# A change to a kernel

A Trainium2 kernel in Tile. Each change is traced through the code before it is run; then its result is given, and at the end why.

## The inputs

From the reference program:

~~~python
D_MODEL = 2048
BATCH = 1
SEQ = 256
DEPTH = 1
N_BRANCH = 4
BRANCH_WIDTH = 512
GLA_HEADS = 4
GLA_DK = 64
GLA_DV = 128
GLA_LOWRANK = 16
GLA_NORMALIZER = 16.0
GLA_CHUNK = 64
LRU_WIDTH = 512
LRU_BLOCKS = 4
LRU_BLOCK_DIM = LRU_WIDTH // LRU_BLOCKS
LRU_CONV = 4
LRU_C = 8.0
NSA_HEADS = 4
NSA_DH = 128
NSA_CMP_LEN = 32
NSA_CMP_STRIDE = 16
NSA_SEL_BLOCK = 64
NSA_SEL_TOPK = 16
NSA_WINDOW = 512
NSA_QBLOCK = 128
RWKV_HEADS = 8
RWKV_DH = 64
RWKV_WIDTH = RWKV_HEADS * RWKV_DH
RWKV_W_LORA = 96
RWKV_A_LORA = 96
RWKV_G_LORA = 256
RWKV_SPLITS = (RWKV_WIDTH, RWKV_WIDTH, RWKV_WIDTH, RWKV_W_LORA, RWKV_A_LORA, RWKV_G_LORA)
RWKV_IN = sum(RWKV_SPLITS)
NUM_BUCKETS = 32
MAX_DISTANCE = 128
D_FF = 5632
FFN_CONV = 3
IN_SPLITS = (
    GLA_HEADS * GLA_DK, GLA_HEADS * GLA_DK, GLA_HEADS * GLA_DV, GLA_HEADS * GLA_DV, GLA_LOWRANK,
    LRU_WIDTH, LRU_WIDTH,
    NSA_HEADS * NSA_DH, 6 * NSA_DH, 3 * NSA_HEADS,
    RWKV_IN,
    N_BRANCH * D_MODEL,
)
NEG_BIG = 1e9
~~~

The reference program's inputs, by name, type and shape:

~~~text
x: float32 [1, 256, 2048]
rel_bias: float32 [32, 4]
attn_norm: float32 [1, 2048]
ffn_norm: float32 [1, 2048]
w_in: float32 [1, 2048, 14044]
gla_w_gk: float32 [1, 16, 256]
gla_b_gk: float32 [1, 256]
gla_out_norm: float32 [1, 128]
lru_conv_w: float32 [1, 4, 512]
lru_conv_b: float32 [1, 512]
lru_w_a: float32 [1, 4, 128, 128]
lru_b_a: float32 [1, 512]
lru_w_i: float32 [1, 4, 128, 128]
lru_b_i: float32 [1, 512]
lru_lambda: float32 [1, 512]
nsa_cmp_pos: float32 [1, 32, 128]
nsa_cmp_k1: float32 [1, 4096, 128]
nsa_cmp_k2: float32 [1, 128, 128]
nsa_cmp_v1: float32 [1, 4096, 128]
nsa_cmp_v2: float32 [1, 128, 128]
nsa_q_norm: float32 [1, 128]
nsa_k_norm: float32 [1, 128]
rwkv_mu: float32 [1, 1984]
rwkv_w0: float32 [1, 512]
rwkv_w_lora: float32 [1, 96, 512]
rwkv_a0: float32 [1, 512]
rwkv_a_lora: float32 [1, 96, 512]
rwkv_g_lora: float32 [1, 256, 512]
rwkv_k_k: float32 [1, 512]
rwkv_k_a: float32 [1, 512]
rwkv_r_k: float32 [1, 8, 64]
rwkv_ln_w: float32 [1, 512]
rwkv_ln_b: float32 [1, 512]
w_branch: float32 [1, 4, 512, 2048]
w_out: float32 [1, 2048, 2048]
ffn_up: float32 [1, 2048, 11264]
ffn_conv_w: float32 [1, 3, 11264]
ffn_conv_b: float32 [1, 11264]
ffn_down: float32 [1, 5632, 2048]
~~~

## The kernel

This version passes the check below. Parts that the changes do not touch are left out, as marked.

~~~python
import math
from contextlib import contextmanager
import numpy as np
import concourse.bacc as bacc
import concourse.bass as bass
import concourse.tile as tile
from concourse import mybir
from concourse.bass_utils import run_bass_kernel_spmd
F32 = mybir.dt.float32
F32R = mybir.dt.float32r
U8 = mybir.dt.uint8
AF = mybir.ActivationFunctionType
ALU = mybir.AluOpType
MULT, ADD, SUB = ALU.mult, ALU.add, ALU.subtract
S = 256
D = 2048
P = 128
NB = 4
DFF = 5632
NEG = -1.0e30
C1 = -0.5 * math.exp(-0.5)
OFF = {}
# ... lines 23 to 31 left out
IN_TOTAL = _o
OFF["pad"] = (IN_TOTAL, 36)
FEAT_GROUPS = (
# ... lines 35 to 47 left out
WIDE = ("r", "gv", "nv")
FFN_PARTS = ((0, 8), (8, 15), (15, 22))
FEAT_W = {n: sum(OFF[m][1] for m in ms) for n, ms in FEAT_GROUPS}
PRM = {}
# ... lines 52 to 59 left out
NPRM = _o
CST = {}
# ... lines 62 to 68 left out
NCST = _o
def _t5_bucket(n):
    n = np.maximum(n, 0)
    nf = np.maximum(n, 1).astype(np.float32)
    large = 16 + (np.log(nf / np.float32(16)) / np.float32(math.log(128 / 16)) * np.float32(16)).astype(np.int32)
    large = np.minimum(large, 31)
    return np.where(n < 16, n, large)
def _constants():
    c = np.zeros((P, NCST), np.float32)
    def put(name, a, rows=slice(0, P)):
        o, w = CST[name]
        c[rows, o:o + w] = a
    p = np.arange(P)
    put("ident", np.eye(P))
# ... lines 83 to 118 left out
def _chunks(w):
    k, n = w.shape
    b = 1024 // n
    return np.ascontiguousarray(w.reshape(k // (b * P), b, P, n).transpose(0, 2, 1, 3)).reshape(k // (b * P), P, b * n)
def _halves(w):
    return _chunks(np.concatenate([w[:, o:o + 256] for o in range(0, w.shape[1], 256)], 0))
def _wide(w):
    return _chunks(np.concatenate([w[:, o:o + 512] for o in range(0, w.shape[1], 512)], 0))
# ... lines 127 to 144 left out
    def put(name, vec):
        o, w = PRM[name]
        prm[:, o:o + w] = np.reshape(vec, (w, P)).T
# ... lines 148 to 197 left out
class Kern:
    def __init__(self, tc, A, pools):
        self.tc, self.nc, self.A = tc, tc.nc, A
        self.pools = pools
        self.nt = 0
    @contextmanager
    def at(self, band):
        tc = self.tc
        old = tc.cur_priority
        tc.cur_priority = self.bands.get(band, BAND[band])
        yield
        self.bands[band] = tc.cur_priority
        tc.cur_priority = old
    def sb(self, tag, shape, dt=F32, name=None):
        self.nt += 1
        return self.pools["m"].tile(list(shape), dt, tag=tag, bufs=BUFS[tag], name=f"{name or tag}_{self.nt}")
    def m4(self, name, a=4):
        t = self.sb("m4", [P, 1024], F32, name)
        return t.rearrange("p (a b) -> p a b", a=a)
    def ft(self, name, a=4):
        t = self.sb("ft", [P, 1024], F32, name)
        return t.rearrange("p (a b) -> p a b", a=a)
    def m2(self, name, a=2):
        t = self.sb("m2", [P, 512], F32, name)
        return t.rearrange("p (a b) -> p a b", a=a)
    def m1(self, name, a=4):
        t = self.sb("m1", [P, 256], F32, name)
        return t.rearrange("p (a b) -> p a b", a=a)
    def ps(self, name="mp"):
        self.nt += 1
        return self.pools["mp"].tile([P, 512], F32, tag="mp", name=f"{name}_{self.nt}")
    def sm(self, shape, name="sm"):
        self.nt += 1
        return self.pools["sm"].tile(list(shape), F32, tag=f"sm{self.nt}", bufs=1, name=f"{name}_{self.nt}")
    def col(self, name, j=0, n=1):
        o = PRM[name][0]
        return self.prm[:, o + j:o + j + n]
    def cst(self, name, rows=slice(0, P)):
        if name in self.plain:
            return self.plain[name]
        o, w = CST[name]
        return self.cstt[rows, o:o + w]
    def act(self, out, in_, func, scale=1.0, bias=0.0, **kw):
        return self.nc.scalar.activation(out, in_, func, bias=bias, scale=scale, **kw)
    def stt(self, out, in0, scalar, in1, op0, op1):
        return self.nc.vector.scalar_tensor_tensor(out, in0, scalar, in1, op0=op0, op1=op1)
    def tt(self, out, a, b, op, eng=None):
        return (eng or self.nc.vector).tensor_tensor(out, a, b, op=op)
    def ts(self, out, a, s1, s2, op0, op1=None, eng=None):
        if op1 is None:
            return (eng or self.nc.vector).tensor_scalar(out, a, s1, None, op0=op0)
        return (eng or self.nc.vector).tensor_scalar(out, a, s1, s2, op0=op0, op1=op1)
    def mm(self, out, lhsT, rhs, start=True, stop=True, **kw):
        return self.nc.tensor.matmul(out, lhsT, rhs, start=start, stop=stop, **kw)
    def stream(self, arr, c0, width, nblk):
        nc = self.nc
        nb, ns = 1024 // width, 512 // width
        for d in range(0, nblk, nb):
# ... lines 256 to 259 left out
            raw = self.pools["w"].tile([P, 1024], F32, tag="raw", bufs=BUFS["raw"], name=f"raw_{self.nt}")
            src = arr[c0 + d // nb]
            if self.first:
                with self.at("load"):
                    nc.sync.dma_start(raw[:, 0:512], src[:, 0:512])
                    nc.sync.dma_start(self.prm, self.A["prm"])
                self.extras.pop(0)()
                with self.at("load"):
                    nc.sync.dma_start(raw[:, 512:1024], src[:, 512:1024])
                self.first = False
            else:
                with self.at("load"):
                    nc.sync.dma_start(raw, src)
            for b in range(2):
                with self.at("split"):
                    self.nt += 1
                    wh = self.pools["w"].tile([P, 512], F32R, tag="wh", bufs=BUFS["wh"], name=f"wh_{self.nt}")
                    wl = self.pools["w"].tile([P, 512], F32R, tag="wl", bufs=BUFS["wl"], name=f"wl_{self.nt}")
                    rb = raw[:, b * 512:(b + 1) * 512]
                    nc.scalar.copy(wh, rb)
                    nc.vector.tensor_tensor(wl, rb, wh.bitcast(F32), op=SUB)
                for o in range(0, 512, width):
                    yield wh[:, o:o + width], wl[:, o:o + width]
    def acc(self):
        self.nt += 1
        t = self.pools["acc"].tile([P, 1024], F32, tag="acc", bufs=2, name=f"acc_{self.nt}")
        return t.rearrange("p (q h t) -> p q h t", q=2, h=2)
    def group_A(self, blocks, nblk, xk, cols=((0, 128), (128, 128)), tiles=None, one=False):
        ps = None
        if tiles is None:
            ps = self.acc()
            tiles = [ps[:, q] for q in range(2)]
        with self.at("big"):
            for kk in range(nblk):
                wh, wl = next(blocks)
                x = xk(kk).rearrange("p h (a i) -> p h i a", a=2)
                for q, (o, w) in enumerate(cols):
                    out = tiles[q][0:w].rearrange("p h (i a) -> p h i a", a=2)
                    m = self.mm(out[:, 0] if one else out, wh[:, o:o + w], x[:, 0] if one else x, start=(kk == 0), stop=False,
                                skip_group_check=True)
                    if self.pin:
                        self.tc.keep_in_program_order(m)
                        self.pin = False
                    if one:
                        self.mm(out[:, 0], wh[:, o:o + w], x[:, 1], start=False, stop=False, skip_group_check=True)
                    self.mm(out[:, 0 if one else 1], wl[:, o:o + w], x[:, 0], start=False, stop=(kk == nblk - 1), skip_group_check=True)
        return [t.rearrange("p h (i a) -> p h a i", a=2) for t in tiles] if ps is None else ps.rearrange(
            "p q h (i a) -> p q h a i", a=2)
    def group_B(self, blocks, nblk, xk, width):
        v = self.acc().rearrange("p q h t -> p q (h t)")
        with self.at("big"):
            for kk in range(nblk):
                wh, wl = (t.rearrange("p (a i) -> p i a", a=2) for t in next(blocks))
                x = xk(kk)
                for tt in range(2):
                    ss = slice(tt * P, tt * P + P)
                    for pi, (a, b) in enumerate(((0, wh), (0, wl), (1, wh))):
                        m = self.mm(v[:, tt, 0:width].rearrange("p (i a) -> p i a", a=2), x[:, a, ss], b, start=(kk == 0 and pi == 0),
                                    stop=(kk == nblk - 1 and pi == 2), skip_group_check=True)
                        if self.pin:
                            self.tc.keep_in_program_order(m)
                            self.pin = False
        return v[:, :, 0:width].rearrange("p t (i a) -> p t a i", a=2)
    def by_half(self, t):
        return t.rearrange("p q (a i) -> p q a i", a=2)
    def fold(self, dst, ps, rows=P):
        dst = self.by_half(dst)
        self.nc.scalar.copy(dst, ps[0:rows, :, 0])
        self.tt(dst, dst, ps[0:rows, :, 1], ADD)
    def pair(self, tag, name):
        return self.sb(tag, [P, 2, 2, 256], F32R, name)
    def split(self, tag, src, name):
        hi, lo = (self.sb(tag, list(src.shape), F32R, name) for _ in range(2))
        self.nc.scalar.copy(hi, src)
        self.tt(lo, src, hi.bitcast(F32), SUB)
        return hi, lo
    def mm3(self, out, a, b, start=True, stop=True):
        for i, (x, y) in enumerate(((0, 0), (0, 1), (1, 0))):
            self.mm(out, a[x], b[y], start=(start and i == 0), stop=(stop and i == 2))
    def hilo(self, src, scale=1.0, names="x", tag="hh"):
        res = []
        for g in range(2):
            t, v = self.pair(tag, names), src[:, 2 * g:2 * g + 2, :]
            self.act(t[:, :, 0, :], v, AF.Copy, scale=scale)
            self.stt(t[:, :, 1, :], v, scale, t[:, :, 0, :].bitcast(F32), MULT, SUB)
            res.append(t)
        return res
    def norm_split(self, src, gname, k0, dst):
        for a in range(src.shape[1]):
            gn = self.col(gname, k0 + a)
            self.act(dst[:, a, 0, :], src[:, a, :], AF.Copy, scale=gn)
            self.stt(dst[:, a, 1, :], src[:, a, :], gn, dst[:, a, 0, :].bitcast(F32), MULT, SUB)
    def norm_sum(self, src, acc=None):
        nc = self.nc
        sq = self.sb("th", [P, 4, 256], F32, "sq")
        self.act(sq, src, AF.Square)
        g = nc.gpsimd
        self.tt(sq[:, 0:2, :], sq[:, 0:2, :], sq[:, 2:4, :], ADD, g)
        red = self.m1("red", 1)[:, 0, :]
        self.tt(red, sq[:, 0, :], sq[:, 1, :], ADD, g)
        if acc is not None:
            self.tt(red, red, acc, ADD, g)
        return red
    def norm_tok(self):
        nc = self.nc
        ss = self.sm([P, 2, 2], "sstok")
        for n, t in enumerate(self.xtok):
            self.tc.keep_in_program_order(self.act(t, t, AF.Square, accum_out=ss[:, n // 2, n % 2:n % 2 + 1]))
        self.rtok = self.sm([P, 2], "rstok")
        nc.vector.tensor_reduce(self.rtok, ss, axis=mybir.AxisListType.X, op=ADD)
        self.act(self.rtok, self.rtok, AF.Sqrt, scale=1.0 / D, bias=self.cst("eps6"))
        nc.vector.reciprocal(self.rtok, self.rtok)
        self.hrtok = self.sm([P, 2], "hrstok")
        self.ts(self.hrtok, self.rtok, 0.5, None, MULT)
        d = self.m1("rsd", 2)
        for tt in range(2):
            self.ts(d[:, tt, :], self.cst("ident"), self.rtok[:, tt:tt + 1], None, MULT)
        ps = self.ps("ss")
        with self.at("big"):
            self.mm(ps[:, 0:256], self.cst("ones"), d.rearrange("p a t -> p (a t)"))
        rs = self.pools["c"].tile([P, 256], F32, tag="rs", bufs=1, name=f"rs_{self.nt}")
        nc.scalar.copy(rs, ps[:, 0:256])
        self.rs = rs
        self.rs4 = rs.unsqueeze(1).broadcast_to([P, 4, 256])
    def norm_fin(self, red):
        nc = self.nc
        ps = self.ps("ss")
        with self.at("big"):
            self.mm(ps[:, 0:256], self.cst("ones"), red)
        rs = self.pools["c"].tile([P, 256], F32, tag="rs", bufs=1, name=f"rs_{self.nt}")
        rt = self.m1("rt", 1)
        self.act(rt[:, 0, :], ps[:, 0:256], AF.Sqrt, scale=1.0 / D, bias=self.cst("eps6"))
        nc.vector.reciprocal(rs, rt[:, 0, :])
        self.rs = rs
        self.rs4 = rs.unsqueeze(1).broadcast_to([P, 4, 256])
    def scaled(self, t, ps, rows=P):
        self.fold(t, ps, rows)
        self.tt(t, t, self.rs4[0:rows, 0:t.shape[1], :], MULT)
    def feat(self, name, hk):
        arr = self.A["wf_" + name]
        w = FEAT_W[name]
        if name in ("gv", "nv"):
            return self.group_B(self.stream(arr, 0, w, 16), 16, hk, w)
        if name in ("lg", "gqk", "gg", "nkv", "nq"):
            F = self.ft(name)
        else:
            with self.at("evac"):
                F = self.sb("th", [P, 4, 256], F32, "F")
        if name == "r":
            tiles = [self.ps("r").rearrange("p (h t) -> p h t", h=2) for _ in range(4)]
            tiles = self.group_A(self.stream(arr, 0, w, 16), 16, hk, cols=[(128 * q, 128) for q in range(4)], tiles=tiles)
            for q in range(4):
# ... lines 412 to 415 left out
        for h in range(2):
            if name == "misc" and h == 0:
                ps = self.group_A(blocks, 16, hk, cols=((0, 124), (124, 96)))
                with self.at("evac"):
                    for q, rows in ((0, 124), (1, 96)):
                        self.scaled(F[0:rows, q:q + 1, :], ps[:, q:q + 1], rows)
            else:
                ps = self.group_A(blocks, 16, hk)
# ... lines 424 to 427 left out
    def setup(self):
        nc, A = self.nc, self.A
        self.bands = {}
        self.extras = []
        self.first = True
        self.chunk = 0
        self.loras = []
        self.pin = False
        c = self.pools["c"]
        with self.at("load"):
# ... lines 438 to 442 left out
        with self.at("load"):
            self.prm = c.tile([P, NPRM], F32, name="prm")
        xg, hl = [], []
        def piece(i):
            g, h = i // 2, i % 2
            if h == 0:
                xg.append(self.sb("mg", [P, 4, 256], F32, "xin"))
            hl.append(self.pair("hh", "h"))
            sl = slice(2 * h, 2 * h + 2)
            with self.at("load"):
                for n in ((0, 1), (1, 2)) if i == 0 else ((0, 2),):
                    nc.sync.dma_start(xg[g][:, 2 * h + n[0]:2 * h + n[1], :], A["xT"][:, 2 * i + n[0]:2 * i + n[1], :])
            with self.at("split"):
                self.norm_split(xg[g][:, sl, :], "attn_g", 2 * i, hl[i])
        self.extras = [lambda i=i: piece(i) for i in range(8)]
        self.every = 1
        self.hl = hl
        ones, eps = c.tile([P, P], F32, name="ones"), c.tile([P, 1], F32, name="eps")
# ... lines 461 to 463 left out
        def consts():
            self.cstt = c.tile([P, NCST], F32, name="cstt")
            self.load_after(self.hl[7][0:1, 1, 1, 0:1], self.cstt, A["cst"])
        def tokens():
            self.xtok = []
            for n in range(4):
                t = self.sb("m4", [P, 1024], F32, "xtok")
                with self.at("load"):
                    self.tc.keep_in_program_order(nc.sync.dma_start(t, A["x"][n]))
                self.xtok.append(t)
        self.consts, self.tokens = consts, tokens
    def shift_evac(self, dst, ps, mu0, n, rows=P):
        for j in range(n):
            m, om = self.col("mu", mu0 + j), self.omu[:, mu0 + j:mu0 + j + 1]
            self.act(dst[0:rows, j, :], ps[0:rows, j, :], AF.Identity, scale=om[0:rows])
            self.stt(dst[0:rows, j, 1:], ps[0:rows, j, :255], m[0:rows], dst[0:rows, j, 1:], MULT, ADD)
    def rwkv_in(self, name, ps):
        if name == "r":
# ... lines 482 to 502 left out
    def load_after(self, dep, dst, src):
        d = dst[0:1]
        while len(d.shape) > 2:
            d = d[:, 0]
        with self.at("load"):
            self.nc.gpsimd.tensor_copy(d[:, 0:1], dep)
            self.nc.sync.dma_start(dst, src)
    def lora_load(self, name, dep):
        t = self.sb("mg", [P, 2, 512], F32, name)
        self.load_after(dep[0:1, 0, 0:1], t, self.A[name].rearrange("p (a n) -> p a n", a=2))
        self.loras.append(t)
    def masks_load(self, dep):
        c, nc = self.pools["c"], self.nc
        self.gm = c.tile([P, 6, 64], U8, name="gm")
        self.hst = c.tile([P, 4, P], F32R, name="hst")
        gmf = self.m2("gmf", 8)[:, 0:6, :]
        hs = self.m2("hstf", 4)
        self.load_after(dep[0:1, 0, 0:1], gmf, self.A["gmask"].rearrange("p (l t) -> p l t", l=6))
        self.load_after(dep[0:1, 0, 0:1], hs, self.A["hst"].rearrange("p (j t) -> p j t", j=4))
        with self.at("mix"):
            nc.gpsimd.tensor_copy(self.gm, gmf)
            nc.vector.tensor_copy(self.hst, hs)
    def rwkv_lora(self):
# ... lines 526 to 534 left out
        f2 = lambda t: t.rearrange("p a t -> p (a t)")
        lora = [t.rearrange("p (a n) -> p a n", a=2) for t in self.split("mg", f2(lora), "lora")]
        for src, idx, bias, dst in ((tw, 0, hw0, thw), (self.rw_xa, 1, ha0, tha)):
            src = self.split("m1", src[0:96, 0, :], "ls")
            for jp in range(2):
                ps = self.ps("lora")
                for q in range(2):
                    j = 2 * jp + q
                    self.mm3(ps[:, q * 256:q * 256 + 256], [t[0:96, idx, j * 128:(j + 1) * 128] for t in lora], src)
                    self.act(dst[:, j, :], ps[:, q * 256:q * 256 + 256], AF.Tanh, scale=0.5, bias=bias[:, j:j + 1])
        self.rw_tha = tha
# ... lines 546 to 552 left out
        self.act(self.eneg, b, AF.Exp, scale=-1.0)
        sg = self.m2("sg")
        self.act(sg, self.rw_xg, AF.Tanh, scale=0.5)
        self.ts(sg, sg, 0.5, 0.5, MULT, ADD)
        gl = [t.rearrange("p (a n) -> p a n", a=2) for t in self.split("mg", f2(gl), "gl")]
        sg = [t.rearrange("p (a n) -> p a n", a=2) for t in self.split("m2", f2(sg), "sg")]
        self.rw_g = self.m4("rw_g")
        for jp in range(2):
            ps = self.ps("gl")
            for q in range(2):
                j = 2 * jp + q
                for kk in range(2):
                    self.mm3(ps[:, q * 256:q * 256 + 256], [t[:, kk, j * 128:(j + 1) * 128] for t in gl], [t[:, kk, :] for t in sg],
                             start=(kk == 0), stop=(kk == 1))
            nc.scalar.copy(self.rw_g[:, 2 * jp:2 * jp + 2, :], ps.rearrange("p (q t) -> p q t", q=2))
    def head_norm(self, sq4, sel, pre, post):
        nc = self.nc
        ps = self.ps("hn")
        for j in range(4):
            self.mm(ps[32 * j:32 * j + 32, 0:256], sel, sq4[:, j, :], tile_position=(0, 32 * j))
        st = self.m1("st", 1)[:, 0, :]
        pre(st, ps[:, 0:256])
        for t in range(2):
            nc.vector.reciprocal(st[:, t * P:(t + 1) * P], st[:, t * P:(t + 1) * P])
        ih = self.sb("m1", [P, 256], F32R, "ih")
        il = self.sb("m1", [P, 256], F32R, "il")
        nc.scalar.copy(ih, st)
        self.tt(il, st, ih.bitcast(F32), SUB)
        for jp in range(2):
            pb = self.ps("hb")
# ... lines 583 to 595 left out
        def pre(out, ps):
            self.ts(out, ps, 1e-24, None, ALU.max)
            self.act(out, out, AF.Sqrt)
        def post(jp, pb):
            self.tt(kk[:, 2 * jp:2 * jp + 2, :], kk[:, 2 * jp:2 * jp + 2, :], pb, MULT)
# ... lines 601 to 618 left out
    def rwkv_ops(self, c):
# ... lines 620 to 622 left out
        T = {}
# ... lines 624 to 627 left out
        self.tt(bk[:, :, 1, :], v(self.rw_k2), v(self.eneg), MULT)
        nc.scalar.copy(bk[64:128, :, 2, :], bk[64:128, :, 0, :])
        self.stt(ar[:, :, 0, 1:], self.rw_kk[:, :, c * 64 + 1:c * 64 + 64], -1.0, self.ein[:, :, c * 64:c * 64 + 63], MULT, MULT)
        self.act(ar[:, :, 0, 0:1], self.rw_kk[:, :, c * 64:c * 64 + 1], AF.Copy, scale=-1.0)
# ... lines 632 to 634 left out
    def flat(self, t):
        return t.rearrange("p j s -> p (j s)")
    def rwkv_blocks(self, Ts):
        nc = self.nc
        H = (slice(0, 64), slice(64, 128))
        n = self.m4("N", 16)
        nd = self.pools["d"].tile([16, P, 64], F32, name="n_rows")
        zd = self.pools["d"].tile([2, 2, 16, 2, 32, 16], F32, name="z_rows")
# ... lines 643 to 651 left out
        nb = self.sb("mg", [P, 32, 32], F32, "N32")
        zb = self.m2("Z32", 32)
        tmp = self.m1("ztmp", 1)[:, 0, :]
        nc.sync.dma_start(self.flat(zb), self.A["z0"])
# ... lines 656 to 673 left out
    def rwkv_corners(self):
# ... lines 675 to 678 left out
        ps1 = self.ps("P").rearrange("p (u s) -> p u s", u=16)
        pp = self.m2("pp", 16)
        lo, hi = slice(0, 32), slice(32, 64)
        for u in range(16):
# ... lines 683 to 686 left out
        ps2 = self.ps("ZP").rearrange("p (u s) -> p u s", u=16)
        for o, eng in ((0, nc.scalar.copy), (64, nc.vector.tensor_copy)):
            r = slice(o, o + 32)
            eng(pp[r], ps1[r])
            for u in range(16):
                self.mm(ps2[r, u, :], y[r, u, lo], pp[r, u, :], tile_position=(o, o))
            eng(z[r, :, hi], ps2[r])
        self.rw_z = z
    def rwkv_pre(self, c, T):
# ... lines 696 to 698 left out
        H = (slice(0, 64), slice(64, 128))
# ... lines 700 to 712 left out
        T["z"], T["mt"] = self.rw_z[:, 4 * c:4 * c + 4, :], mt
        uv = self.sb("m2", [P, 4, 2, 64], F32, "uv")
        nc.gpsimd.memset(uv[0:64, :, 0, :], 0.0)
        nc.gpsimd.memset(uv[64:128, :, 1, :], 0.0)
# ... lines 717 to 724 left out
        if c < 3:
            ec = self.rw_ec[:, :, c:c + 1]
            ht = self.sb("m4", [P, 4, 3, 64], F32, "ht")
            self.tt(ht[:, :, 0:2, :].rearrange("p j a s -> p j (a s)"), bk[:, :, 0:2, :].rearrange("p j a s -> p j (a s)"),
                    ec.broadcast_to([P, 4, 128]), MULT)
            nc.scalar.copy(ht[64:128, :, 2, :], ht[64:128, :, 0, :])
            tk = self.sb("m2", [P, 2, 4, 64], F32, "tk")
            pt = [self.ps("TK")[:, 0:256].rearrange("p (j d) -> p j d", j=4) for _ in range(2)]
            for j in range(4):
# ... lines 734 to 738 left out
            for par in range(2):
                nc.scalar.copy(tk[:, par], pt[par])
            T["tk"] = tk
        return T
    def rwkv_chain(self, c, T, st):
        nc = self.nc
        H = (slice(0, 64), slice(64, 128))
# ... lines 746 to 749 left out
        for j, par, h in heads:
            self.mm(ps[h, j, :], mt[:, par, j, 0:64], uv[:, j, par, :], start=(j == 0), stop=(st is None), skip_group_check=True)
        if st is not None:
            for j, par, h in heads:
                self.mm(ps[h, j, :], ar[h, j, 0, :], st[h, j, :], start=False, stop=True, skip_group_check=True)
        g = self.m1("G")
        nc.scalar.copy(g, ps)
        ps = g4("U")
        for j in range(4):
            for h in H:
                self.mm(ps[h, j, :], z[h, j, :], g[h, j, :])
        nc.vector.tensor_copy(uv[0:64, :, 0, :], ps[0:64])
        nc.scalar.copy(uv[64:128, :, 1, :], ps[64:128])
        new = None
        if c < 3:
            tk = T["tk"]
            ps = g4("S")
            for j in range(4):
                for par in range(2):
                    self.mm(ps[H[par], j, :], tk[:, par, j, :], uv[:, j, par, :])
            new = self.sb("st", [P, 4, 64], F32, "st")
            if st is None:
                nc.vector.tensor_copy(new, ps)
            else:
                sd = self.m1("sd")
                ec = self.rw_ec[:, :, c:c + 1]
                self.tt(sd, st, ec.broadcast_to([P, 4, 64]), MULT)
                self.tt(new, sd, ps, ADD)
        ps = g4("Yo")
        for j, par, h in heads:
            self.mm(ps[h, j, :], uv[:, j, par, :], mt[:, par, j, 64:128], start=(j == 0), stop=(st is None), skip_group_check=True)
        if st is not None:
            for j, par, h in heads:
                self.mm(ps[h, j, :], st[h, j, :], ar[h, j, 1, :], start=False, stop=True, skip_group_check=True)
        nc.scalar.copy(self.rw_y[:, :, c * 64:c * 64 + 64], ps)
        return new
    def rwkv_post(self):
        nc = self.nc
        y = self.rw_y
        bd = self.sb("bdr", [P, P], F32R, "bd")
        nc.vector.tensor_copy(bd, self.cst("bd1"))
        def head_sums(name, pair):
            ps = self.ps(name)
            for q in range(2):
                for i in range(2):
                    self.mm(ps[:, q * 256:(q + 1) * 256], bd, pair[:, q, i, :], start=(i == 0), stop=(i == 1))
            return ps.rearrange("p (q t) -> p q t", q=2)
# ... lines 797 to 802 left out
        def pre(out, ps):
            self.act(out, ps, AF.Sqrt, scale=1.0 / 64, bias=self.cst("epsln"))
        def post(jp, pb):
            for q in range(2):
                j = 2 * jp + q
                self.stt(yc[:, j, :], yc[:, j, :], self.col("ln_w", j), pb[:, q, :], MULT, MULT)
# ... lines 809 to 819 left out
    def rwkv_head(self):
        self.rwkv_kk()
        self.rw_ec = self.sm([P, 4, 4], "ec")
        self.nc.vector.tensor_copy(self.rw_ec, self.ein[:, :, 63:256:64])
        self.rw_T = [self.rwkv_ops(c) for c in range(4)]
        self.rwkv_blocks(self.rw_T)
    def rwkv(self):
        Ts = self.rw_T
        self.rw_y = self.m4("rw_y")
        self.rwkv_pre(0, Ts[0])
        st = None
        for c in range(4):
            if c < 3:
                self.rwkv_pre(c + 1, Ts[c + 1])
            st = self.rwkv_chain(c, Ts[c], st)
        return self.rwkv_post()
    def gelu2(self, out, x, tmp):
        self.act(tmp, x, AF.Square)
        self.ts(tmp, tmp, 0.044715, 1.0, MULT, ADD)
        self.tt(tmp, tmp, x, MULT)
        self.act(tmp, tmp, AF.Tanh, scale=math.sqrt(2.0 / math.pi))
        self.stt(out, tmp, 1.0, x, ADD, MULT)
    def lru_in(self, name, ps):
        if name == "lx":
            xc = self.ft("xc")
            for j in range(4):
                self.act(xc[:, j, :], ps[:, j, :], AF.Identity, scale=self.col("conv_w", 12 + j), bias=self.col("conv_b", j))
                for k in (2, 1, 0):
                    d = 3 - k
                    self.stt(xc[:, j, d:], ps[:, j, :S - d], self.col("conv_w", 4 * k + j), xc[:, j, d:], MULT, ADD)
            self.lr_xc = xc
        else:
            self.lr_g = ps
# ... lines 853 to 908 left out
    def gla_in(self, name, ps):
        nc = self.nc
        if name == "gqk":
            self.ts(ps[:, 0:2, :], ps[:, 0:2, :], 0.125, None, MULT)
            self.gl_qk = ps
        elif name == "gv":
            v = self.ft("glv", 2)
            for tt in range(2):
                self.act(self.by_half(v)[:, tt], ps[:, tt], AF.Copy, scale=self.rtok[:, tt:tt + 1])
            self.gl_v = v
        else:
            self.gl_g = ps
    def gla_decay(self):
# ... lines 922 to 925 left out
        for j in range(2):
            m = self.mm(ps[:, j * 256:(j + 1) * 256], sw[96:112, 0, j * 128:(j + 1) * 128], self.pk[96:112, :],
                        tile_position=(96, 0))
            if j == 0:
                self.tc.keep_in_program_order(m)
        z, l = self.m2("gz"), self.m2("gl")
        for j in range(2):
            self.act(z[:, j, :], ps[:, j * 256:(j + 1) * 256], AF.Identity, bias=self.col("b_gk", j))
# ... lines 934 to 936 left out
        self.stt(l, z, 0.0, l, ALU.min, SUB)
        b = self.m2("gb")
        for j in range(2):
            nc.vector.tensor_tensor_scan(b[:, j, :], self.cst("ones")[:, 0:1].broadcast_to([P, 256]), l[:, j, :], 0.0, op0=MULT, op1=ADD)
        self.gl_b = b
    def pinned(self, fn):
        mm = self.mm
        def one(*a, **kw):
            return self.tc.keep_in_program_order(mm(*a, **kw))
        self.mm = one
        res = fn()
        self.mm = mm
        self.pin = True
        return res
    def gla(self):
        nc = self.nc
        H = (slice(0, 64), slice(64, 128))
# ... lines 954 to 956 left out
        self.stt(self.gl_g, t, 1.0, self.gl_g, ADD, MULT)
        st = [self.m1("gst", 4) for _ in range(2)]
        idb = self.cst("eye64").unsqueeze(1).broadcast_to([P, 4, 64])
        def scores(Q, K):
            out = [self.ps("gs")[:, 0:256].rearrange("p (a t) -> p a t", a=4) for _ in range(2)]
            for j in range(2):
                for tl in range(2):
                    for odd in range(2):
                        for par in range(2):
                            o = odd ^ par
                            sl = slice(tl * 128 + 64 * o, tl * 128 + 64 * o + 64)
                            self.mm(out[par][H[o], 2 * j + tl, :], K[H[par], j, sl], Q[H[par], j, sl])
            return out
        def operands(lv):
            m = 1 << lv
            bv = b.rearrange("p j (n m) -> p (j n) m", m=2 * m)
            e = self.m2("ge")
            ev = e.rearrange("p j (n m) -> p (j n) m", m=2 * m)
            self.tt(ev, bv, bv[:, :, m - 1:m].broadcast_to([P, 256 // m, 2 * m]), SUB)
            self.act(e, e, AF.Abs)
            self.act(e, e, AF.Exp, scale=-1.0 / 16)
            qe = self.m4("qe")
            self.tt(qe.rearrange("p (a j) t -> p a j t", a=2), qk.rearrange("p (a j) t -> p a j t", a=2),
                    e.unsqueeze(1).broadcast_to([P, 2, 2, 256]), MULT)
            return qe
        qes = [operands(0)]
        ps = self.pinned(lambda: scores(qk[:, 0:2, :], qk[:, 2:4, :]))
        for par in range(2):
            self.tt(st[par], ps[par], idb, MULT)
        qes.append(operands(1))
        blk, st = st, [self.m2("gst", 4) for _ in range(2)]
        for par in range(2):
            nc.gpsimd.memset(st[par][64:128, :, 0:64], 0.0)
        sx = self.m2("gsx", 4)
        for _ in range(2):
            yield
        for lv in range(8):
# ... lines 994 to 997 left out
            if lv == 6:
                py = [self.ps("gy")[0:64, 0:256].rearrange("p (a t) -> p a t", a=4) for _ in range(2)]
                def cross():
                    for j in range(2):
                        for tl in range(2):
                            s0 = tl * 128
                            for par in range(2):
                                h = H[par]
                                self.mm(py[par][:, 2 * j + tl, :], qe[h, 2 + j, s0:s0 + 64], qe[h, j, s0 + 64:s0 + 128])
                self.pinned(cross)
                for par in range(2):
                    nc.vector.tensor_copy(st[par][0:64, :, 64:128], py[par])
            elif lv < 6:
                ps = self.pinned(lambda: scores(qe[:, 0:2, :], qe[:, 2:4, :]))
                mask = self.gm[:, lv:lv + 1, :].broadcast_to([P, 4, 64])
                for par in range(2):
                    nc.vector.copy_predicated(blk[par], mask, ps[par])
                    if lv == 5:
                        for o, h in enumerate(H):
                            nc.scalar.copy(st[par][h, :, 64 * o:64 * o + 64], blk[par][h])
            else:
                px = [self.ps("gx")[:, 0:256].rearrange("p (j t) -> p j t", j=2) for _ in range(2)]
                def far():
                    for j in range(2):
                        for par in range(2):
                            h = H[par]
                            self.mm(px[par][:, j, :], qe[h, 2 + j, 0:128], qe[h, j, 128:256])
                self.pinned(far)
                for par in range(2):
                    nc.scalar.copy(sx[:, 2 * par:2 * par + 2, :], px[par])
        yield
        o = self.m4("go")
        v = self.gl_v
        for j in range(2):
            ps = self.ps("go")
            for par in range(2):
                hh = 2 * j + par
                vs = slice(hh * 128, hh * 128 + 128)
                pq = ps[:, par * 256:(par + 1) * 256]
                self.mm(pq[:, 0:128], v[:, 0, vs], st[par][:, 2 * j, :])
                self.mm(pq[:, 128:256], v[:, 0, vs], sx[:, 2 * par + j, :], start=True, stop=False)
                self.mm(pq[:, 128:256], v[:, 1, vs], st[par][:, 2 * j + 1, :], start=False, stop=True)
            nc.scalar.copy(o[:, 2 * j:2 * j + 2, :], ps.rearrange("p (q t) -> p q t", q=2))
        sq = self.m4("gosq")
        self.act(sq, o, AF.Square)
        hg = self.sm([P, 1], "hg")
        self.ts(hg, self.col("gla_g"), 0.5, None, MULT)
        def pre(out, ps):
            self.act(out, ps, AF.Sqrt, scale=1.0 / 128, bias=self.cst("eps6"))
        def post(jp, pb):
            sl = slice(2 * jp, 2 * jp + 2)
            self.tt(o[:, sl, :], o[:, sl, :], pb, MULT)
# ... lines 1050 to 1053 left out
    def nsa_bias(self):
        nc = self.nc
        oh = self.sb("m4", [P, 1024], F32, "oh")
        nc.gpsimd.dma_start(oh[0:33, 0:388], self.A["oh"])
        ohr = self.sb("m2", [P, 512], F32R, "ohr")
        nc.scalar.copy(ohr[0:33, 0:384], oh[0:33, 0:384])
        tab = self.split("bdr", oh[0:33, 384:388], "rel")
        dr = self.pools["d"].tile([128, 4, 384], F32, name="bias_rows")
        for hp in range(2):
            row = self.m4("row", 1)[:, 0, 0:768].rearrange("p (h s) -> p h s", h=2)
            for q in range(2):
                h = 2 * hp + q
                ps = self.ps("rb")
                for i, t in enumerate(tab):
                    self.mm(ps[:, 0:384], t[:, h:h + 1].broadcast_to([33, P]), ohr[0:33, 0:384], start=(i == 0), stop=(i == 1))
                (nc.scalar.copy if q else nc.vector.tensor_copy)(row[:, q, :], ps[:, 0:384])
            nc.gpsimd.dma_start(dr[:, 2 * hp:2 * hp + 2, :], row)
        tz = self.m4("tz")
# ... lines 1072 to 1079 left out
    def nsa_gates(self):
        g = self.sm([P, 2, 12], "gate")
        ps = self.ps("gt")
        for tt in range(2):
            self.nc.tensor.transpose(ps[:, tt * 124:tt * 124 + 124], self.pk[0:124, tt * 128:(tt + 1) * 128], self.cst("ident")[0:124, 0:124])
        for tt in range(2):
            self.act(g[:, tt, :], ps[:, tt * 124 + 112:tt * 124 + 124], AF.Tanh, scale=0.5)
        self.ts(g, g, 0.5, 0.5, MULT, ADD)
        self.ns_g = g
    def nsa_in(self, name, ps):
        nc = self.nc
        if name == "nkv":
            self.ns_kv = ps
        elif name == "nv":
            v = self.sb("xg", [P, 512], F32, "nv").rearrange("p (a t) -> p a t", a=2)
            for tt in range(2):
                self.act(self.by_half(v)[:, tt], ps[:, tt], AF.Copy, scale=self.rtok[:, tt:tt + 1])
            self.ns_v = v
        else:
            self.ns_q = ps
# ... lines 1100 to 1105 left out
        for tt in range(2):
# ... lines 1107 to 1115 left out
    def nsa_blocks(self):
# ... lines 1117 to 1120 left out
        def part(w, qr, X):
            with self.at("load"):
                self.nt += 1
                rv = self.pools["w"].tile([P, 8, 128], F32, tag="raw", bufs=BUFS["raw"], name=f"raw_{self.nt}")
                nc.sync.dma_start(rv, self.A["cmp1"][4 * w + qr].rearrange("p (l j) -> p l j", l=8))
            with self.at("mix"):
                for l in range(8):
                    a = l % 4
                    self.mm(ps[32 * a:32 * a + 15, 128 * w:128 * w + 128], X[:, 8 * qr + l, :], rv[:, l, :],
                            start=(qr == 0 and l < 4), stop=(qr == 3 and l >= 4), tile_position=(0, 32 * a))
            self.pin = True
        for w in range(2):
            X = self.m2("cx", 1)[:, 0, 0:480].rearrange("p (l n) -> p l n", l=32)
            base = kv[:, w, :]
            for half in range(2):
                src = base[:, 16 * half:16 * half + 240].rearrange("p (n l) -> p l n", l=16)
                self.tt(X[:, 16 * half:16 * half + 16, :], src,
                        self.col("cpos", 16 * half, 16).unsqueeze(2).broadcast_to([P, 16, 15]), ADD)
            if w == 0:
                self.extras += [lambda: None] * 2
                self.every = 1
            for qr in range(4):
                self.extras.append(lambda w=w, qr=qr, X=X: part(w, qr, X))
    def nsa_compress(self):
        nc = self.nc
        kv = self.ns_kv
        res = []
        for w in range(2):
            hid, tmp = self.sm([P, 15], "hid"), self.sm([P, 15], "hidt")
            part = self.sb("bdr", [P, P], F32, "c1p")
            nc.gpsimd.memset(part, 0.0)
            for a in range(4):
                r = slice(32 * a, 32 * a + 15)
                (nc.scalar.copy if a % 2 else nc.vector.tensor_copy)(part[r], self.ns_c1[r, 128 * w:128 * w + 128])
            ph = self.ps("c1s")
            self.mm(ph[:, 0:15], part, self.cst("sel4"))
            nc.scalar.copy(hid, ph[:, 0:15])
            self.gelu2(hid, hid, tmp)
            self.ts(hid, hid, 0.5, None, MULT)
            res.append(hid)
        sw = self.m1("cw2", 2)
        nc.gpsimd.dma_start(sw, self.A["sw2"][:, 0:256].rearrange("p (a n) -> p a n", a=2))
        ps = self.ps("c2")
        self.mm(ps[:, 0:15], sw[:, 0, :], res[0])
        kc = self.sm([P, 15], "kc")
        nc.vector.tensor_copy(kc, ps[:, 0:15])
        self.mm(ps[0:15, 128:256], res[1], sw[:, 1, :])
        vc = self.sm([P, 128], "vc")
        nc.scalar.copy(vc[0:15, :], ps[0:15, 128:256])
        self.ns_vc = vc
        sq = self.m2("ksq")
        self.act(sq, kv[:, 2:4, :], AF.Square)
        p1 = self.ps("kss")
        self.mm(p1, self.cst("ones"), sq.rearrange("p a t -> p (a t)"))
        sc = self.sm([P, 15], "kcsq")
        self.act(sc, kc, AF.Square)
        p2 = self.ps("kcs")
        self.mm(p2[:, 0:15], self.cst("ones"), sc)
        rk = self.m2("krt")
        self.act(rk.rearrange("p a t -> p (a t)"), p1, AF.Sqrt, scale=1.0 / 128, bias=self.cst("eps6"))
        rc = self.sm([P, 15], "kcr")
        self.act(rc, p2[:, 0:15], AF.Sqrt, scale=1.0 / 128, bias=self.cst("eps6"))
        nc.vector.reciprocal(rc, rc)
        for a in range(2):
            for t in range(2):
                r = rk[:, a, t * P:(t + 1) * P]
                nc.vector.reciprocal(r, r)
        kn = self.m4("kn")[:, 0:2, :]
        self.stt(kn, kv[:, 2:4, :], self.col("kg"), rk, MULT, MULT)
        self.stt(kc, kc, self.col("kg"), rc, MULT, MULT)
        self.ns_kn, self.ns_kc = kn, kc
    def nsa(self):
        nc = self.nc
        q, rq, kn, kc, vc, v, tz = self.ns_q, self.ns_rq, self.ns_kn, self.ns_kc, self.ns_vc, self.ns_v, self.ns_tz
        AX = mybir.AxisListType.X
        y = self.m4("nsy")
        idn = self.cst("ident")
        vs, ks = self.split("ops", v, "v"), self.split("ops", kn, "kn")
        ps = self.ps("nc").rearrange("p (a n) -> p a n", n=64)
        lc = self.sm([P, 8, 15], "lc")
        for tt in range(2):
            for h in range(4):
                i = 4 * tt + h
                self.mm(ps[:, i, 0:15], q[:, h, tt * 128:(tt + 1) * 128], kc)
                self.stt(lc[:, i, :], ps[:, i, 0:15], rq[:, i:i + 1], self.ns_bc[:, tt, h, :], MULT, ADD)
        mx, sm3 = self.sm([P, 8], "mx"), self.sm([P, 8, 3], "sums")
        nc.vector.tensor_reduce(mx, lc, axis=AX, op=ALU.max)
        self.tt(lc, lc, mx.unsqueeze(2).broadcast_to([P, 8, 15]), SUB)
        self.act(lc, lc, AF.Exp)
        mc = self.cst("mc").rearrange("p (t n) -> p t n", t=2).unsqueeze(2).broadcast_to([P, 2, 4, 15])
        self.tt(lc.rearrange("p (t h) n -> p t h n", t=2), lc.rearrange("p (t h) n -> p t h n", t=2), mc, MULT)
        nc.vector.tensor_reduce(sm3[:, :, 0], lc, axis=AX, op=ADD)
        self.ts(sm3[:, :, 0], sm3[:, :, 0], 1e-30, None, ALU.max)
        nm = self.sm([P, 8, 2], "nm")
        w = self.sm([P, 8, 3], "wts")
        for tt in range(2):
            L = 128 * (tt + 1)
            bo = 0 if tt else 128
            pts = []
            for h in range(4):
                i = 4 * tt + h
                ps = self.ps("sc")[:, 0:2 * L].rearrange("p (a s) -> p a s", a=2)
                qs = self.split("bdr", q[:, h, tt * 128:(tt + 1) * 128], "q")
                self.mm3(ps, qs, [t[:, :, 0:L] for t in ks])
                pt = self.m4("pt", 1)[:, 0, 0:2 * L].rearrange("p (a s) -> p a s", a=2)
                self.stt(pt, ps, rq[:, i:i + 1], tz[:, h:h + 1, bo:bo + L].broadcast_to([P, 2, L]), MULT, ADD)
                nc.vector.tensor_reduce(nm[:, i, :], pt, axis=AX, op=ALU.max)
                self.ts(nm[:, i, :], nm[:, i, :], -1.0, None, MULT)
                for a in range(2):
                    self.act(pt[:, a, :], pt[:, a, :], AF.Exp, bias=nm[:, i, a:a + 1], accum_out=sm3[:, i, 1 + a:2 + a])
                pts.append(pt)
            ws = w[:, 4 * tt:4 * tt + 4, :]
            nc.vector.reciprocal(ws, sm3[:, 4 * tt:4 * tt + 4, :])
            self.tt(ws, ws, self.ns_g[:, tt, :].rearrange("p (g h) -> p h g", g=3), MULT)
            lt = lc[:, 4 * tt:4 * tt + 4, :]
            self.tt(lt, lt, ws[:, :, 0:1].broadcast_to([P, 4, 15]), MULT)
            for h in range(4):
                for a in range(2):
                    self.act(pts[h][:, a, :], pts[h][:, a, :], AF.Copy, scale=ws[:, h, 1 + a:2 + a])
            srcs = [(None, 0)] + [(a, s) for a in range(2) for s in range(tt + 1)]
            po = self.ps("no")
            for n, (a, st) in enumerate(srcs):
                pp = self.ps("ptp").rearrange("p (h t) -> p h t", h=4)
                rows = 15 if a is None else 128
                for h in range(4):
                    src = lt[:, h, :] if a is None else pts[h][:, a, st * 128:(st + 1) * 128]
                    nc.tensor.transpose(pp[0:rows, h, :], src, idn)
                if a is None:
                    pT = self.m2("pT", 4)
                    nc.scalar.copy(pT[0:rows], pp[0:rows])
                    self.mm(po, vc[0:15, :], pT[0:rows].rearrange("p h t -> p (h t)"), start=(n == 0), stop=False)
                else:
                    cs = slice(a * 128, (a + 1) * 128)
                    self.mm3(po, [t[:, st, cs] for t in vs], self.split("m2", pp.rearrange("p h t -> p (h t)"), "pT"),
                             start=False, stop=(n == len(srcs) - 1))
            nc.vector.tensor_copy(y[:, :, tt * 128:(tt + 1) * 128], po.rearrange("p (h t) -> p h t", h=4))
        return y
    def gates(self, th, blocks, hk):
        v = self.group_B(blocks, 16, hk, 512)
        with self.at("evac"):
            for tt in range(2):
                self.act(self.by_half(th)[:, tt], v[:, tt], AF.Tanh, scale=self.hrtok[:, tt:tt + 1])
    def branch(self, n, cg, yk, th, first):
        v = self.group_B(self.stream(self.A["w_branch"], 8 * n + 2 * cg, 512, 4), 4, yk, 512)
        with self.at("evac"):
            if first:
                self.merged[cg] = self.sb("mg", [P, 2, 512], F32, f"merged{cg}")
            m, t = self.merged[cg], self.by_half(th)
            for tt in range(2):
                self.stt(self.by_half(m if first else th)[:, tt], t[:, tt], 1.0, v[:, tt], ADD, MULT)
                if not first:
                    self.tt(m[:, tt], m[:, tt], th[:, tt], ADD)
    def turned(self, src):
        res = []
        for g in range(2):
            ps = self.ps("tr").rearrange("p (a t) -> p a t", a=2)
            for a in range(2):
                for tt in range(2):
                    o = (2 * g + a) * P
                    self.nc.tensor.transpose(ps[:, a, tt * P:(tt + 1) * P], src[:, tt, o:o + P], self.cst("ident"))
            t = self.pair("hh", "mg")
            self.act(t[:, :, 0, :], ps, AF.Copy, scale=0.5)
            self.stt(t[:, :, 1, :], ps, 0.5, t[:, :, 0, :].bitcast(F32), MULT, SUB)
            res.append(t)
        return res
    def tick(self, most=0):
        if len(self.pending) > most:
            self.pending.pop(0)()
    def pairs(self, hl):
        return lambda kk: hl[kk // 2][:, kk % 2]
    def full(self, out):
        nc = self.nc
        self.setup()
        hk = self.pairs(self.hl)
        def feats(names, fn):
            for n in names:
                ps = self.feat(n, hk)
                if n == "r":
                    def norm(ps=ps, fn=fn):
                        with self.at("evac"):
                            self.norm_tok()
                            fn("r", ps)
                        self.lora_load("lora", self.rw_r)
                    self.extras = [self.consts, self.tokens, lambda: None, norm]
                    continue
                self.every = 2
                with self.at("evac"):
                    fn(n, ps)
                if n == "k":
                    self.lora_load("g_lora", self.rw_k)
                    self.masks_load(self.rw_k)
        self.merged, self.pending = [None] * 4, []
        def merge(n, y, first=False, then=None):
            yk = self.pairs(y)
            blocks = self.stream(self.A["w_gate"], n * 32, 512, 64)
            for cg in range(4):
                with self.at("evac"):
                    th = self.sb("th", [P, 2, 512], F32, "th")
                self.gates(th, blocks, hk)
                self.pending.append(lambda cg=cg, th=th: self.branch(n, cg, yk, th, first))
                self.tick(1)
                if then and cg == 2:
                    with self.at("mix"):
                        then()
        feats(("r", "k", "misc"), self.rwkv_in)
        with self.at("mix"):
            self.rwkv_lora()
            self.rwkv_head()
        feats(("lx", "lg"), self.lru_in)
        with self.at("mix"):
            y = self.hilo(self.lru(), names="yb", tag="yh")
        feats(("v",), self.rwkv_in)
        merge(1, y, True, self.rwkv_corners)
        with self.at("mix"):
            y = self.hilo(self.rwkv(), names="yd", tag="yh")
# ... lines 1336 to 1339 left out
        def step():
            with self.at("mix"):
                next(steps, None)
        self.extras = [step] * 14
        self.every = 3
        merge(3, y)
        self.pin = False
        for _ in steps:
            pass
# ... lines 1349 to 1354 left out
        while self.extras:
            self.extras.pop(0)()
        self.pin = False
        with self.at("mix"):
            self.nsa_bias()
# ... lines 1360 to 1378 left out
                xr = self.sb("mg", [P, 4, 256], F32, "xres")
# ... lines 1380 to 1412 left out
    def glu(self, g, up, h2):
# ... lines 1414 to 1419 left out
        with self.at("evac"):
            u = self.sb("th", [P, 4, 256], F32, "u")
            for q in range(4):
# ... lines 1423 to 1426 left out
                self.stt(u[:, q, 2:], ps[:, q, :254], w(0), u[:, q, 2:], MULT, ADD)
            th = self.m2("uth")
            self.act(th, u[:, 0:2, :], AF.Tanh, scale=0.5)
            self.stt(th, th, 1.0, u[:, 0:2, :], ADD, MULT)
# ... lines 1431 to 1435 left out
BAND = {"load": 0, "split": 1_000_000, "evac": 2_000_000, "mix": 3_000_000, "big": 4_000_000}
BUFS = {"raw": 5, "wh": 6, "wl": 6, "hh": 8, "m4": 8, "fd": 1, "ft": 3, "mg": 4, "yh": 2, "ops": 4, "m2": 4, "m1": 4, "st": 2, "bdr": 3,
        "pk": 1, "xa": 1, "xg": 1, "th": 2}
def open_pools(tc, stack):
    e = stack.enter_context
    return {
        "c": e(tc.tile_pool(name="c", bufs=1)),
        "sm": e(tc.tile_pool(name="sm", bufs=1)),
        "w": e(tc.tile_pool(name="w", bufs=1)),
        "m": e(tc.tile_pool(name="m", bufs=1)),
        "mp": e(tc.tile_pool(name="mp", bufs=4, space=bass.MemoryType.PSUM)),
        "acc": e(tc.tile_pool(name="acc", bufs=2, space=bass.MemoryType.PSUM)),
        "d": e(tc.tile_pool(name="d", bufs=1, space=bass.MemoryType.DRAM)),
    }
def kernel(**inputs):
    from contextlib import ExitStack
    arrays = _layout({k: np.asarray(v) for k, v in inputs.items()})
    nc = bacc.Bacc("TRN2", target_bir_lowering=False, num_devices=1)
    A = {n: nc.dram_tensor("in_" + n, a.shape, mybir.dt.from_np(a.dtype), kind="ExternalInput").ap() for n, a in arrays.items()}
    out = nc.dram_tensor("out", (P, 16, S), F32, kind="ExternalOutput").ap()
    with tile.TileContext(nc, schedule_with_timeline_sim=True) as tc, ExitStack() as stack:
        Kern(tc, A, open_pools(tc, stack)).full(out)
    r = run_bass_kernel_spmd(nc, [{"in_" + n: a for n, a in arrays.items()}], core_ids=[0])
    o = np.asarray(r.results[0]["out"])
    return np.ascontiguousarray(o.transpose(2, 1, 0).reshape(1, S, D))
~~~

## The check

Each version is built for the chip and then run in the instruction-level simulator with its race detector on. The run must end, and the outputs must be finite and agree with the reference within bounds. A version can fail by a data race, a semaphore race, a deadlock, NaN or inf, wrong values, a read of memory that it has not written, or a refusal by the build. The simulator fills memory that was never written with NaN and refuses most reads of bytes that still belong to an earlier tile. Tile gives a tile its slot at its first write; tiles of one tag take their slots in the order in which the code first writes them, while other ready work may be reordered; a deadlock over slots is found when the kernel is built.

## Change 1, to the kernel above

~~~diff
--- before.py
+++ after.py
@@ -333,7 +333,9 @@
         self.nc.scalar.copy(hi, src)
         self.tt(lo, src, hi.bitcast(F32), SUB)
         return hi, lo
-    def mm3(self, out, a, b, start=True, stop=True):
+    def mm3(self, out, a, b, start=True, stop=True, turns=False):
+        if turns:
+            out, b = out.rearrange("p (i a) -> p i a", a=2), [t.rearrange("p (a i) -> p i a", a=2) for t in b]
         for i, (x, y) in enumerate(((0, 0), (0, 1), (1, 0))):
             self.mm(out, a[x], b[y], start=(start and i == 0), stop=(stop and i == 2))
     def hilo(self, src, scale=1.0, names="x", tag="hh"):
@@ -1196,6 +1198,7 @@
         y = self.m4("nsy")
         idn = self.cst("ident")
         vs, ks = self.split("ops", v, "v"), self.split("ops", kn, "kn")
+        vcs = self.split("st", vc[0:15, :], "vc")
         ps = self.ps("nc").rearrange("p (a n) -> p a n", n=64)
         lc = self.sm([P, 8, 15], "lc")
         for tt in range(2):
@@ -1246,14 +1249,13 @@
                     src = lt[:, h, :] if a is None else pts[h][:, a, st * 128:(st + 1) * 128]
                     nc.tensor.transpose(pp[0:rows, h, :], src, idn)
                 if a is None:
-                    pT = self.m2("pT", 4)
-                    nc.scalar.copy(pT[0:rows], pp[0:rows])
-                    self.mm(po, vc[0:15, :], pT[0:rows].rearrange("p h t -> p (h t)"), start=(n == 0), stop=False)
+                    self.mm3(po, vcs, self.split("m2", pp[0:rows].rearrange("p h t -> p (h t)"), "pT"), stop=False, turns=True)
                 else:
                     cs = slice(a * 128, (a + 1) * 128)
                     self.mm3(po, [t[:, st, cs] for t in vs], self.split("m2", pp.rearrange("p h t -> p (h t)"), "pT"),
-                             start=False, stop=(n == len(srcs) - 1))
-            nc.vector.tensor_copy(y[:, :, tt * 128:(tt + 1) * 128], po.rearrange("p (h t) -> p h t", h=4))
+                             start=False, stop=(n == len(srcs) - 1), turns=True)
+            nc.vector.tensor_copy(y[:, :, tt * 128:(tt + 1) * 128].rearrange("p (a h) t -> p a h t", a=2),
+                                  po.rearrange("p (h t a) -> p a h t", h=2, a=2))
         return y
     def gates(self, th, blocks, hk):
         v = self.group_B(blocks, 16, hk, 512)
~~~

### Trace

1. The diff, hunk by hunk.
 - `mm3` gains `turns=False`. When set, `out` is viewed as `(i a) -> i a` and each `b` as `(a i) -> i a`, a=2.
 - `nsa` gains `vcs = self.split("st", vc[0:15, :], "vc")`: two F32R [15,128] tiles in tag `st`, bufs 2.
 - The compressed-branch product loses its fp32 `pT` tile, copy and single matmul. It now uses `mm3` on `vcs` and a `split("m2", ...)` of `pp[0:rows]`.
 - The other `mm3` into `po` gets `turns=True`.
 - The evacuation into `y` reads `po` as `(h t a) -> a h t` and writes `y` as `(a h) t -> a h t`.

2. Does the new keyword disturb other callers of `mm3`? The default is False, and the printed callers in `rwkv_lora` and the score product `self.mm3(ps, qs, ...)` do not pass it. Their `out` and `b` stay as they were. With `turns` the list comprehension rebuilds `b` before the loop, so `b[0]` and `b[1]` keep their hi/lo meaning.

3. Shapes of the turned matmul. `po` is [128,512], one 2 KiB bank, viewed as [128,256,2] with free strides 2 and 1. `b` is [K,512], viewed as [K,256,2] with strides 1 and 256. Both run 256 by 2, so 512 moving columns meet 512 outputs, which is the one-bank limit the Trainium skill gives for a matmul. Partitions come from dim 0 in both. The stationary operand is [15,128] in the first call and [128,128] in the others, so M=128 and K=15 or 128, matching the moving operand. All operands of a call are F32R in SBUF, and the output is F32 in PSUM.

4. Does the permutation come back correctly? Matmul column (i,a) reads source column a*256+i and writes `po` column 2i+a. The source column is head*128+t.
 - Head 0, t=0: a=0, i=0, column 0. The evacuation with a=0, h=0, t=0 reads column 0 and writes head a*2+h = 0.
 - Head 1, t=5: source 133, a=0, i=133, column 266. The evacuation with a=0, h=1, t=5 reads (1*128+5)*2+0 = 266 and writes head 1.
 - Head 2, t=0: source 256, a=1, i=0, column 1. The evacuation with a=1, h=0 reads column 1 and writes head 2.
 - Head 3, t=127: source 511, a=1, i=255, column 511. The evacuation reads (128+127)*2+1 = 511 and writes head 3.
 The indices agree at both ends and in the middle.

5. Is every matmul into `po` turned alike? For tt=0, `srcs` has 3 entries: None, (0,0), (1,0). For tt=1 it has 5. Entry 0 takes the first `mm3` with `turns=True`, and every other entry takes the second with `turns=True`. No untouched matmul writes `po`, so no sum mixes column orders.

6. Accumulation flags. The old call had `start=(n == 0)`, and the None entry is always n=0. The new call uses the default `start=True`, so only its i=0 matmul has start; i=1 and i=2 accumulate over all 512 columns. `stop=False` keeps stop off. Later calls pass `start=False`, and the last one (n=2 or n=4) stops at i=2. One group sits in the bank: 9 matmuls for tt=0, 15 for tt=1. The first start write covers all 512 columns on 128 partitions, so `has_written` is set everywhere for the adds, as the Trainium skill's PSUM page describes.

7. Who writes the bytes that `vcs` reads? In `nsa_compress`, `nc.scalar.copy(vc[0:15, :], ps[0:15, 128:256])` fills rows 0 to 14 and all 128 columns. The split reads exactly `vc[0:15, :]`. `self.nc.scalar.copy(hi, src)` writes all of hi, then `self.tt(lo, src, hi.bitcast(F32), SUB)` writes all of lo. Rows 15 to 127 of the slots are never read, because the tiles have only 15 rows.

8. Could the `st` slots deadlock? Tag `st` has 2 slots. In `rwkv_chain`, `new` is created for c=0,1,2. State 0 is last read during c=1, state 1 during c=2 and state 2 during c=3. vcs hi takes the slot of state 1 and vcs lo the slot of state 2. Both are freed by RWKV work which the code writes before `nsa` and which does not consume attention results. The two new tiles live through both tt trips, but no later `st` request is printed. No cycle forms from the printed lines. Slot size: a state is 4*64*4 = 1024 bytes per partition, a vcs tile 128*4 = 512, so the maximum does not grow.

9. Could the `m2` slots deadlock? Each split takes two of 4 slots, and the None entry now takes two instead of one. Hi and lo are written from `pp`, read by three matmuls, then dead. For tt=1 the five splits request 10 tiles; the third split needs the first split's slots, whose matmuls depend only on `vcs`, those two tiles and `po`. `rk` and `sq`, the `m2` tiles of `nsa_compress`, end before this. No tile here waits for a later one. The [15,512] tile is 2048 bytes per partition, equal to the tag's existing size.

10. Is the split of `pp[0:rows]` legal and written? `rows` is 15, and four transposes write `pp[0:15, h, :]` for h=0..3, so all 512 columns of 15 rows exist. ScalarE reads PSUM to write hi. VectorE takes one PSUM input (`src`) and one SBUF input (hi), within the one-PSUM-input rule in the Trainium skill's PSUM page. Both start in partition 0. The two engines touch one bank, but lo reads hi, so the semaphore on hi separates them; Tile also orders the reuse of the `pp` bank after both readers.

11. Does the evacuation remain ordered and legal? `nc.vector.tensor_copy` reads a 4-byte PSUM operand with free dims 2,2,128 and strides 1,256,2, and writes SBUF with strides 512,256,1. That is three free dims on each side with equal shapes. It reads all 512 columns after the stopping matmul through Tile's dependency on `po`. The stride of two costs time only.

12. Precision. The old fp32 product becomes hi*hi + hi*lo + lo*hi, where the index pairs (0,0),(0,1),(1,0) match `vcs` as `a` and the pT split as `b`. The dropped term is lo*lo. The weights are softmax terms times a sigmoid gate and `vc` is finite, so no overflow arises.

13. Weighing. No certain fault appears. The riskiest new access is the strided read of `po`, closed by `po.rearrange("p (h t a) -> p a h t", h=2, a=2)` inverting `mm3`'s views; next is the reuse of tag `st`, closed by its only printed users being `rwkv_chain`. The unseen lines could hold another `st` user, a small residual risk. The forecast is that the version passes.

Verdict before the run: it passes the check (chance of passing: 93 in 100).

### Result

The version passed the check. It also gave the right result on a Trainium2 chip.

## Why change 1 passed

A near version deadlocked:

~~~text
DeadlockException: Deadlock detected!
Tile xres_1229_8167 (needed by I-8168, InstDMACopy from kernel.py::1382) is waiting for a slot of tag 'mg' of pool 'm' (bufs=4); all of that tag's slots are held by merged0_336_2362, merged1_370_2590, merged2_408_2891, merged3_503_3490.
Tile q_890_6031 (needed by I-6033, InstTensorTensor from kernel.py::245) is waiting for a slot of tag 'bdr' of pool 'm' (bufs=3); all of that tag's slots are held by q_889_6030, vc_880_5997, vc_881_5998.
[cut]
~~~

From that version to this one:

~~~diff
--- before.py
+++ after.py
@@ -1199,5 +1199,5 @@
         idn = self.cst("ident")
         vs, ks = self.split("ops", v, "v"), self.split("ops", kn, "kn")
-        vcs = self.split("bdr", vc[0:15, :], "vc")
+        vcs = self.split("st", vc[0:15, :], "vc")
         ps = self.ps("nc").rearrange("p (a n) -> p a n", n=64)
         lc = self.sm([P, 8, 15], "lc")
~~~

The place that could most easily have broken is where `vcs` lives. Both its tiles are made before the score loop and read by the first `mm3` into `po` in each `tt` trip, so they hold their slots across all the `q` splits of both trips.

This version uses `self.split("st", vc[0:15, :], "vc")`. Tag `st` has 2 slots, and its only other printed user is `new` in `rwkv_chain`, whose last state is read at c=3 without needing anything from `nsa`.

The near version differed only in using `"bdr"`, with 3 slots. Its message names the holders `vc_880_5997`, `vc_881_5998` and `q_889_6030`, with `q_890_6031` waiting. Counting names from 880 (`nc` 882, `lc` 883, `mx` 884, `sums` 885, `nm` 886, `wts` 887, `sc` 888) makes 889 and 890 the hi and lo of the first head at tt=0. The lo tile lacked a slot; the `vc` tiles wait for products that need those scores. With `st`, the `q` pair needs 2 of 3 `bdr` slots. The `xres` wait on `mg` is likely downstream.

The deciding rule, slots held until the last reader, comes from the code and the message. The column order also holds: `"p (h t a) -> p a h t"` undoes the views in `mm3`.

The trace in hindsight. The forecast was right. Step 8 decided it: two long-lived tiles in a two-slot tag whose earlier states drain independently. Steps 4 to 6 close the other real risk, the column permutation and the single accumulation group of 9 and 15 matmuls. Steps 8 and 13 rested on no `st` user standing in the left-out lines; the build settles that no slot cycle arises. The chip result settles that the strided `po` read and the rounding are acceptable for the tested inputs. The trace did not ask how tight `bdr` would have been, which the near version shows.

To carry over. When a change adds split tiles that stay live across a loop, add them to the tiles each trip needs at once in the same tag and compare with its `bufs`; two held plus a hi/lo pair does not fit in three.
